# A change to a kernel

A Trainium2 kernel in Tile. Each change is traced through the code before it is run; then its result is given, and at the end why.

## The inputs

From the reference program:

~~~python
D_MODEL = 2048
BATCH = 1
SEQ = 256
DEPTH = 1
GRID_W = 64
CTX_LEN = 256
LRU_WIDTH = D_MODEL // 2
LRU_HEADS = 8
LRU_HEAD_DIM = LRU_WIDTH // LRU_HEADS
LRU_C = 8.0
CONV_W = 4
CONV_LEFT = 2
SGU_WIDTH = D_MODEL // 2
SGU_GROUPS = 8
SGU_GROUP_DIM = SGU_WIDTH // SGU_GROUPS
CHUNK = 128
ROWS_PER_CHUNK = CHUNK // GRID_W
MIX_WIDTH = LRU_WIDTH + SGU_WIDTH
IN_WIDTH = 2 * LRU_WIDTH + 2 * SGU_WIDTH
PEER_HEADS = 8
PEER_NKEYS = 128
PEER_EXPERTS = PEER_NKEYS * PEER_NKEYS
PEER_QDIM = 256
PEER_HALF = PEER_QDIM // 2
PEER_TOPK = 16
PEER_BLOCK = 128
N_MOD = 6
EPS = 1e-6
kernel_name = "hybrid_rglru_sgu_peer_prefix_dit"
_drawn_inputs = setup_inputs
def setup_inputs(seed: int = 0) -> dict:
    key = jax.random.key(seed)
    ks = jax.random.split(key, 32)
    f32 = jnp.float32
    D = D_MODEL
    def nrm(k, shape, scale):
        return jax.random.normal(k, shape, f32) * scale
    u_a = jax.random.uniform(ks[14], (DEPTH, 2, LRU_WIDTH), f32, 0.9, 0.999)
    s_a = u_a ** (1.0 / LRU_C)
    lru_lambda = jnp.log(s_a) - jnp.log1p(-s_a)
    return {
        "x": nrm(ks[0], (BATCH, SEQ, D), 1.0),
        "c": nrm(ks[1], (BATCH, D), 1.0),
        "ctx": nrm(ks[2], (BATCH, CTX_LEN, D), 1.0),
        "c_ctx": nrm(ks[3], (D,), 1.0),
        "w_mod": nrm(ks[4], (DEPTH, D, N_MOD * D), D ** -0.5),
        "b_mod": nrm(ks[5], (DEPTH, N_MOD * D), 0.02),
        "norm1_g": 1.0 + nrm(ks[6], (DEPTH, D), 0.02),
        "norm2_g": 1.0 + nrm(ks[7], (DEPTH, D), 0.02),
        "w_in": nrm(ks[8], (DEPTH, D, IN_WIDTH), D ** -0.5),
        "conv_w": nrm(ks[9], (DEPTH, CONV_W, LRU_WIDTH), CONV_W ** -0.5),
        "conv_b": nrm(ks[10], (DEPTH, LRU_WIDTH), 0.02),
        "lru_wa": nrm(ks[11], (DEPTH, 2, LRU_HEADS, LRU_HEAD_DIM, LRU_HEAD_DIM), LRU_HEAD_DIM ** -0.5),
        "lru_ba": nrm(ks[12], (DEPTH, 2, LRU_WIDTH), 0.02),
        "lru_wx": nrm(ks[13], (DEPTH, 2, LRU_HEADS, LRU_HEAD_DIM, LRU_HEAD_DIM), LRU_HEAD_DIM ** -0.5),
        "lru_bx": nrm(ks[15], (DEPTH, 2, LRU_WIDTH), 0.02),
        "lru_lambda": lru_lambda,
        "sgu_w": nrm(ks[16], (DEPTH, SGU_GROUPS, CHUNK, CHUNK), CHUNK ** -0.5),
        "sgu_b": nrm(ks[17], (DEPTH, SGU_GROUPS, CHUNK), 0.02),
        "w_out": nrm(ks[18], (DEPTH, MIX_WIDTH, D), MIX_WIDTH ** -0.5),
        "peer_wq": nrm(ks[19], (DEPTH, D, PEER_HEADS * PEER_QDIM), D ** -0.5),
        "peer_k1": nrm(ks[20], (DEPTH, PEER_HEADS, PEER_NKEYS, PEER_HALF), PEER_HALF ** -0.5),
        "peer_k2": nrm(ks[21], (DEPTH, PEER_HEADS, PEER_NKEYS, PEER_HALF), PEER_HALF ** -0.5),
        "peer_u": nrm(ks[22], (DEPTH, PEER_EXPERTS, D), D ** -0.5),
        "peer_v": nrm(ks[23], (DEPTH, PEER_EXPERTS, D), PEER_HEADS ** -0.5),
        "final_g": 1.0 + nrm(ks[24], (D,), 0.02),
    }
def setup_inputs(seed=0):
    import zlib
    import numpy as np
    out = dict(_drawn_inputs(seed))
    spreads = {}
    factors = {'norm1_g': 2.949,
     'norm2_g': 6.639,
     'lru_ba': 8.0,
     'lru_bx': 8.0,
     'sgu_b': 8.0,
     'final_g': 2.917}
    for name, (base, spread) in spreads.items():
        noise = np.random.default_rng([zlib.crc32(name.encode()), seed]).standard_normal(out[name].shape)
        drawn = base * np.exp(spread * noise) if base else spread * noise
        out[name] = __import__('jax').numpy.asarray(drawn.astype(out[name].dtype))
    for name, factor in factors.items():
        out[name] = (out[name] * factor).astype(out[name].dtype)
    return out
~~~

## The kernel

This version passes the check below. Parts that the changes do not touch are left out, as marked.

~~~python
from contextlib import ExitStack
import concourse.bass as bass
import concourse.tile as tile
from concourse import mybir
from concourse._compat import with_exitstack
from concourse.masks import make_identity
F32 = mybir.dt.float32
F32R = mybir.dt.float32r
BF = mybir.dt.bfloat16
F16 = mybir.dt.float16
U32 = mybir.dt.uint32
AF = mybir.ActivationFunctionType
ALU = mybir.AluOpType
AX = mybir.AxisListType
P = 128
D = 2048
KD = D // P
T = 256
NH = 8
# ... lines 20 to 26 left out
N_RAW, N_HL = 4, 5
# ... lines 28 to 30 left out
O_RP = N_HL * D
N_R = O_RP + 9728
@with_exitstack
def layer_kernel(ctx: ExitStack, tc: tile.TileContext, I, out, dbg=None):
    nc = tc.nc
    V, S, G, TE = nc.vector, nc.scalar, nc.gpsimd, nc.tensor
    poolr = ctx.enter_context(tc.tile_pool(name="sr", bufs=1))
    poolf = ctx.enter_context(tc.tile_pool(name="sf", bufs=1))
    psum = ctx.enter_context(tc.tile_pool(name="ps", bufs=1, space=bass.MemoryType.PSUM))
# ... lines 40 to 44 left out
    ra = poolr.tile([P, N_R], F32R, name="ra")
    hnc = poolc.tile([P, 8192], F32R, name="hnc")
    pb = [psum.tile([P, 512], F32, name=f"bank{i}") for i in range(8)]
    def q_(off, n):
        assert O_Q + off + n <= N_F
        return fa[:, O_Q + off:O_Q + off + n]
    def r_(off, n):
        assert O_RP + off + n <= N_R
        return ra[:, O_RP + off:O_RP + off + n]
    sm_used = [0]
    def small(n):
        o = sm_used[0]
        sm_used[0] += n
        assert sm_used[0] <= N_SM
        return fa[:, o:o + n]
# ... lines 60 to 62 left out
    order = []
    pos = [0]
    loaded = set()
    def emit_load(i):
        if i < len(order):
            loaded.add(i)
            key, parts = order[i]
            base = O_RAW + (i % N_RAW) * D
# ... lines 71 to 78 stand in the diff
        return i, fa[:, O_RAW + (i % N_RAW) * D:O_RAW + (i % N_RAW + 1) * D]
    def done(i):
# ... lines 81 to 90 stand in the diff
    for q in range(4):
# ... lines 92 to 107 stand in the diff
        return I["peer_v"][i][:, c0:c1]
    for j in range(GRP):
        add("u", j)
    for r in range(NGRP):
        if r + 1 < NGRP:
            for j in range(GRP):
                add("u", (r + 1) * GRP + j)
        if r == NGRP - 2:
            for j in range(GRP):
                order.append((("va", r * GRP + j), [(0, 1536, v_cols(r * GRP + j, 0, 1536))]))
            for j in VB_ORDER:
                order.append((("vb", r * GRP + j),
                              [(q * 512, 512, v_cols(r * GRP + j + q, 1536, 2048)) for q in range(4)]))
        else:
            for j in range(GRP):
                add("v", r * GRP + j)
                if r == 0 and j % 2 == 1:
                    add("mD", j // 2)
    cols = small(264)
    S.dma_start(cols, I["cols"])
    ident = small(128)
    make_identity(nc, ident)
    iota_f = small(128)
    G.iota(iota_f, pattern=[[1, 128]], base=0, channel_multiplier=0,
           allow_small_or_imprecise_dtypes=True)
    iota_b = small(64).bitcast(BF)
    V.tensor_copy(iota_b, iota_f)
    sc0 = cols[:, 0:32]
    n1g, n2g = cols[:, 32:48], cols[:, 48:64]
    bm = cols[:, 64:160]
    cw, cb = cols[:, 160:192], cols[:, 192:200]
# ... lines 139 to 145 stand in the diff
    gA2 = small(16)
    ss = small(8)
    rs = small(8)
    cvec = small(16)
    tmp16 = [small(16) for _ in range(3)]
    lnA, lnB, lnC = small(16), small(16), small(16)
    fin = small(16)
    row_tmp = small(128)
    xl = q_(0, 4096).rearrange("p (t d) -> p t d", t=2)
# ... lines 155 to 161 stand in the diff
    HN_LO = (HNL_LO, HNC_LO)
    emit_load(0)
    emit_load(1)
    emit_load(2)
    emit_load(3)
    for t in range(2):
        S.dma_start(xl[:, t, :], I["x"][t])
    for t in range(2):
        S.dma_start(xc_[:, t, :], I["ctx"][t])
    def rstd(dst, sums, n, tmp):
        V.tensor_scalar(tmp, sums, 1.0 / n, EPS, op0=ALU.mult, op1=ALU.add)
# ... lines 173 to 180 stand in the diff
        la, lb, lc = tmp16
        V.tensor_scalar(lb, lam, -1.0, None, op0=ALU.mult)
        V.tensor_tensor(la, lam, lb, op=ALU.max)
        S.activation(la, la, AF.Exp, scale=-1.0)
        V.tensor_scalar(lc, la, 2.0, None, op0=ALU.add)
        V.reciprocal(lc, lc)
        V.tensor_tensor(la, la, lc, op=ALU.mult)
        V.tensor_tensor(lc, la, la, op=ALU.mult)
        V.tensor_scalar(cvec, lc, 1.0 / 19.0, 1.0 / 17.0, op0=ALU.mult, op1=ALU.add)
        for q in (15, 13, 11, 9, 7, 5, 3, 1):
            V.tensor_tensor(cvec, cvec, lc, op=ALU.mult)
            V.tensor_scalar(cvec, cvec, 1.0 / q, None, op0=ALU.add)
        V.tensor_tensor(cvec, cvec, la, op=ALU.mult)
        V.tensor_scalar(lb, lb, 0.0, None, op0=ALU.max)
        V.scalar_tensor_tensor(cvec, cvec, 2.0, lb, op0=ALU.mult, op1=ALU.add)
        V.tensor_scalar(cvec, cvec, -8.0, None, op0=ALU.mult)
    hl_n = [0]
    pending = []
    def split(i, raw, widths=(1024, 1024)):
        parts = []
        def half(w, c):
            o = (hl_n[0] % N_HL) * D
            hl_n[0] += 1
            h, l, x = ra[:, o:o + w], ra[:, o + 1024:o + 1024 + w], raw[:, c:c + w]
            S.activation(h, x, AF.Copy)
            V.tensor_tensor(l, x, h.bitcast(F32), op=ALU.subtract)
            parts.append((h, l))
        def rest():
            half(widths[1], widths[0])
            done(i)
        assert not pending
# ... lines 212 to 217 stand in the diff
    def mm3(dst, wh, wl, mh, ml, first, last, skip=False):
        TE.matmul(dst, wh, mh, start=first, stop=False, skip_group_check=skip)
        TE.matmul(dst, wh, ml, start=False, stop=False, skip_group_check=skip)
        TE.matmul(dst, wl, mh, start=False, stop=last, skip_group_check=skip)
# ... lines 222 to 239 stand in the diff
    def new_segment(bank):
# ... lines 241 to 251 stand in the diff
                            bm[:, 16 * m + j0:16 * m + j1].unsqueeze(2).to_broadcast([P, j1 - j0, 2]),
                            op=ALU.add)
        V.scalar_tensor_tensor(gA[:, j0:j1, :], mod1[:, 1, j0:j1, :], 1.0,
                               n1g[:, j0:j1].unsqueeze(2).to_broadcast([P, j1 - j0, 2]),
# ... lines 256 to 262 stand in the diff
                o = (2 * c + t) * P
                TE.transpose(b[:, o:o + P], src[:, t, k * P:(k + 1) * P], ident)
        for c in range(2):
            o = slice(c * T, (c + 1) * T)
            S.activation(f[:, o], b[:, o], AF.Identity, scale=gA[:, k, c:c + 1], bias=mod1[:, 0, k, c:c + 1])
            V.tensor_copy(HN_HI[c][:, ks], f[:, o])
# ... lines 269 to 291 stand in the diff
                             MSB[0:2, g * 512 + b * P:g * 512 + (b + 1) * P], ident[0:2, 0:2])
        both = bank[:, 0:32].rearrange("p (a m y) -> p m y a", a=2, m=2)
        for m in range(2):
            V.tensor_reduce(mod1[:, m, 4 * q:4 * q + 4, :].rearrange("p b c -> p (b c)"), both[:, m],
                            axis=AX.X, op=ALU.add)
        finish_mod1(4 * q, 4 * q + 4)
    ready = []
    def ahead():
# ... lines 300 to 314 stand in the diff
        yield
        q, tmp = slice(2 * c, 2 * c + 2), ss[:, 4 + 2 * c:6 + 2 * c]
        V.tensor_scalar(tmp, ss[:, q], 1.0 / D, EPS, op0=ALU.mult, op1=ALU.add)
        S.activation(tmp, tmp, AF.Sqrt)
        yield
        V.reciprocal(rs[:, q], tmp)
        for t in range(2):
            S.activation(src[:, t, :], src[:, t, :], AF.Copy, scale=rs[:, 2 * c + t:2 * c + t + 1])
# ... lines 323 to 329 stand in the diff
            k = 4 * (q - 1)
            if q == 0:
                if i in (1, 2, 3):
                    run(nx)
                if i in (2, 3, 4):
                    run(nctx)
# ... lines 336 to 363 stand in the diff
            hn_tile(k + 2)
# ... lines 365 to 372 stand in the diff
    XC = q_(6144, 4096).rearrange("p (h t) -> p h t", h=NH)
    for q in range(3):
# ... lines 375 to 381 stand in the diff
            V.scalar_tensor_tensor(o, xp[:, :, q:q + 256], cw[:, 8 * q + h:8 * q + h + 1], o,
# ... lines 383 to 400 stand in the diff
    fb = poolb.tile([P, 8192], F32, name="fb")
    AA = fb[:, 0:2048].rearrange("p (d h t) -> p d h t", d=2, h=2)
    RR = fb[:, 2048:4096].rearrange("p (d h t) -> p d h t", d=2, h=2)
    II = fb[:, 4096:6144].rearrange("p (d h t) -> p d h t", d=2, h=2)
    YL = fb[:, 6144:8192].rearrange("p (h t) -> p h t", h=NH)
    A2S = [q_(o, D).rearrange("p (d h t) -> p d h t", d=2, h=2) for o in (10240, 10240, 0, 0)]
    UG = q_(0, D).rearrange("p (g t) -> p g t", g=NH)
    LW = q_(2048, D)
    LWV = LW.rearrange("p (g d h j) -> p g d h j", g=2, d=2, h=4)
    GATE = q_(2048, D).rearrange("p (h t) -> p h t", h=NH)
# ... lines 411 to 466 stand in the diff
        for a in range(2):
            k = 2 * i + a
            for t in range(2):
                ts_ = slice(k * T + t * P, k * T + (t + 1) * P)
                for n in range(2):
                    ns = slice(n * 512, (n + 1) * 512)
# ... lines 473 to 488 stand in the diff
        for t in range(2):
            for n in range(2):
                S.activation(VG[:, t, n * 512:(n + 1) * 512], pb[2 * t + n], AF.Gelu_apprx_tanh)
    v3 = VGf.rearrange("p (g c) -> p g c", c=P)
    def layer_norm():
        V.tensor_reduce(lnA, v3, axis=AX.X, op=ALU.add)
        V.tensor_scalar(lnA, lnA, 1.0 / P, None, op0=ALU.mult)
        V.tensor_tensor(v3, v3, lnA.unsqueeze(2).to_broadcast([P, 16, P]), op=ALU.subtract)
        yield
        sq = YS.rearrange("p g t -> p (g t)")
        S.activation(sq, VGf, AF.Square)
        yield
        V.tensor_reduce(lnB, sq.rearrange("p (g c) -> p g c", c=P), axis=AX.X, op=ALU.add)
        rstd(lnC, lnB, P, lnB)
        yield
        V.tensor_tensor(v3, v3, lnC.unsqueeze(2).to_broadcast([P, 16, P]), op=ALU.mult)
        yield
    def branch(banks, dst, step):
        for i in range(8):
            ahead()
            cur = ready.pop(0)
            for a in range(2):
                k = 2 * i + a
                for h in range(NH):
                    hs = slice(h * P, (h + 1) * P)
                    mm3(banks[h // 2][:, (h % 2) * T:(h % 2 + 1) * T], cur[a][0][:, hs], cur[a][1][:, hs],
# ... lines 515 to 523 stand in the diff
                         AF.Gelu_apprx_tanh)
# ... lines 525 to 539 stand in the diff
    wst = wsg[:, 0:1024].rearrange("p (g t) -> p g t", g=NH)
    bsr = wsg[:, 1024:2048].rearrange("p (g t) -> p g t", g=NH)
    mb = [pb[5], pb[6], pb[7], pb[5]]
    YR_HI = r_(0, 4096).rearrange("p (k t) -> p k t", k=16)
# ... lines 544 to 550 stand in the diff
            TE.matmul(mb[g // 2][:, o + n * P:o + (n + 1) * P], VG[:, n, g * P:(g + 1) * P], wst[:, g, :],
                      start=g % 2 == 0 and n == 0, stop=True, skip_group_check=True)
    def mixed(g):
        o = (g % 2) * T
        V.tensor_tensor(YS[:, g, :].rearrange("p (n t) -> p n t", n=2),
                        mb[g // 2][:, o:o + T].rearrange("p (n t) -> p n t", n=2),
                        bsr[:, g:g + 1, :].to_broadcast([P, 2, P]), op=ALU.add)
    def parts_of(y, k0, n):
        ks = slice(k0, k0 + n)
# ... lines 560 to 566 stand in the diff
        if i == 4:
            for t in range(2):
                G.dma_start(XR[:, t, :], I["x"][t])
            V.tensor_tensor(YL, YL, GATE, op=ALU.mult)
        if i == 3:
            for g in range(6):
                mix(g)
        if i == 4:
            for g in range(6):
                mixed(g)
            G.dma_start(BROW, I["b_gate"])
        if i == 5:
            for g in (6, 7):
                mix(g)
        if i == 6:
            for g in (6, 7):
# ... lines 583 to 598 stand in the diff
        TE.transpose(bank[0:16, 0:P], cols16, ident)
        S.activation(row_tmp[0:16, :], bank[0:16, 0:P], AF.Copy)
        d = dram.tile([16, P], F32, name=name)
        G.dma_start(d, row_tmp[0:16, :])
        return d
    branch(pb[0:4], UG, step_u)
    tap("yl", YL)
    def wo_mm(i, t, n, w):
        ts_ = slice(t * P, (t + 1) * P)
        ns = slice((n % 2) * 512, (n % 2 + 1) * 512)
        wh, wl = w[n // 2]
        mm3(pb[4 * t + n], YR_HI[:, i, ts_], YR_LO[:, i, ts_], wh[:, ns], wl[:, ns], i == 0, i == 15)
    for i in range(14):
        ahead()
        cur = ready.pop(0)
        if i in (1, 2):
            gs = slice(4 * i - 4, 4 * i)
            V.tensor_tensor(YS[:, gs, :], YS[:, gs, :], UG[:, gs, :], op=ALU.mult)
            parts_of(YS[:, gs, :], 4 + 4 * i, 4)
        for q in range(2):
            for t in (1, 0):
# ... lines 620 to 625 stand in the diff
    V.tensor_tensor(modl[:, 16:48], modl[:, 16:48], bm[:, 48:80], op=ALU.add)
    V.scalar_tensor_tensor(gA2, modl[:, 32:48], 1.0, n2g, op0=ALU.add, op1=ALU.mult)
    S.activation(fin[:, 15:16], ident[:, 0:1], AF.Sqrt)
    dg = [small(128), small(128)]
    for t in (1, 0):
        for n in range(4):
            for i in range(2):
                wo_mm(14 + i, t, n, last2[i])
            sl = slice(n * 512, (n + 1) * 512)
            V.tensor_tensor(XN[:, t, sl], pb[4 * t + n], M2ROW[:, sl], op=ALU.mult)
            (G if t else V).tensor_tensor(X1[:, t, sl], XN[:, t, sl], XR[:, t, sl], op=ALU.add)
            S.activation(XN[:, t, sl], X1[:, t, sl], AF.Square, accum_out=fin[:, 4 * t + n:4 * t + n + 1])
            if t == 0 and n > 1:
# ... lines 639 to 641 left out
                V.tensor_scalar(dg[u], ident, rs[:, u:u + 1], None, op0=ALU.mult)
    tap("ys", YS)
    tap("x1", X1)
    x1d = dram.tile([P, 4096], F32, name="x1d")
    G.dma_start(x1d, fb[:, 4096:8192])
    KY = q_(8192, 2048)
    G.dma_start(KY[:, 0:1024], I["k1t"])
    G.dma_start(KY[:, 1024:2048], I["k2t"])
    HH = r_(0, 4096).rearrange("p (k t) -> p k t", k=KD)
    HL = r_(4096, 4096).rearrange("p (k t) -> p k t", k=KD)
    HF = [q_(256 * i, 256) for i in range(4)]
    def norm2(k):
        b = pb[4 + k % 4]
        f = HF[k % 4]
        for t in (1, 0):
            TE.matmul(b[:, t * P:(t + 1) * P], X1[:, t, k * P:(k + 1) * P], dg[t],
                      start=t == 1, stop=True, skip_group_check=True)
        S.activation(f, b[:, 0:T], AF.Identity, scale=gA2[:, k:k + 1], bias=modl[:, 16 + k:17 + k])
        V.tensor_copy(HH[:, k, :], f)
        V.tensor_tensor(HL[:, k, :], f, HH[:, k, :].bitcast(F32), op=ALU.subtract)
    QT = q_(0, 4096).rearrange("p (q t) -> p q t", q=16)
    SS = q_(4096, 4096).rearrange("p (t q n) -> p t q n", t=2, q=16)
    uq = {}
    def prep_u(n):
        i, raw = take(("u", n))
        uq[n] = split(i, raw)
# ... lines 668 to 678 left out
    def ahead2():
        if todo:
            ahead()
        elif tasks:
# ... lines 683 to 686 left out
            i, raw = take((f, n))
# ... lines 688 to 700 left out
    def scores(t, half, banks):
        for q4 in (2 * half, 2 * half + 1):
            bank = banks[q4 % 2]
# ... lines 704 to 708 left out
    def queries(half, step):
        for i in range(8):
            ahead2()
            cur = ready.pop(0)
            for a in range(2):
# ... lines 714 to 716 left out
                wh, wl = cur[a]
# ... lines 718 to 724 left out
        for q in range(4):
            src, dst = pb[4 * half + q].rearrange("p (a t) -> p a t", a=2), QT[:, 8 * half + 2 * q:8 * half + 2 * q + 2, :]
# ... lines 727 to 734 left out
    OH = [q_(12288 + 1024 * i, 1024) for i in range(2)]
# ... lines 736 to 756 left out
    def routing():
# ... lines 758 to 781 left out
        for t in range(2):
# ... lines 783 to 807 left out
            bank = pb[4]
# ... lines 809 to 820 left out
    TB = 8
# ... lines 822 to 834 left out
    def gate_weights(r):
        NB = T // TB
        cur = onehots(r, 0, OH[0])
        pend = None
        yield
        for b in range(NB):
            o2, gp = cur
            bank = pb[6 + b % 2].rearrange("p (t q i) -> p t q i", t=TB, q=2)
# ... lines 843 to 852 left out
            if b + 1 < NB:
                cur = onehots(r, b + 1, OH[(b + 1) % 2])
# ... lines 855 to 865 left out
    def u_step(n, prep, fill):
        parts = uq.pop(n)
        bank = pb[n % 4][:, 0:T]
# ... lines 869 to 880 left out
    def w_split(n, slot=None, early=False):
# ... lines 882 to 885 left out
        wh, wl = slot
        def part(t):
# ... lines 888 to 897 left out
    def v_mm(first, last, parts, w, banks, ts_=(0, 1), held=False):
        c = 0
        for vh, vl in parts:
            m = vh.shape[1] // 512
            for t in ts_:
                wt = slice(t * P, (t + 1) * P)
                for q in range(m):
                    sl = slice(q * 512, (q + 1) * 512)
                    mm3(banks[t][c + q], w[0][:, wt], w[1][:, wt], vh[:, sl], vl[:, sl], first, last)
# ... lines 907 to 909 left out
    def flush(r, banks, c0, qt=None):
        if qt is None:
            qt = [(q, t) for q in range(len(banks[0])) for t in range(2)]
        for q, t in qt:
            sl = slice(c0 + q * 512, c0 + (q + 1) * 512)
            bank = banks[t][q]
            if r == 0:
                if t == 0:
                    V.tensor_copy(YACC[:, t, sl], bank)
                else:
                    S.activation(YACC[:, t, sl], bank, AF.Copy)
            else:
                V.tensor_tensor(YACC[:, t, sl], bank, YACC[:, t, sl], op=ALU.add)
# ... lines 923 to 934 left out
    def query_step(i):
        if i < 2:
            scores(i, 0, pb[2 * i:2 * i + 2])
# ... lines 938 to 943 left out
    ahead()
# ... lines 945 to 947 left out
    for n in range(GRP):
        u_step(n, ahead2, route_fill)
        if n in (1, 2):
            scores(n - 1, 1, pb[2 + 2 * n:4 + 2 * n])
        if n == 2:
            tap("s", SS)
# ... lines 954 to 960 stand in the diff
            pass
        while late:
            late.pop(0)()
    def v_head(r, banks, steps=()):
        two = [vq.pop(r * GRP + j) for j in range(2)]
        for j in range(2):
            v_mm(j == 0, False, *two[j], banks, (0,), held=True)
# ... lines 968 to 970 left out
        for j in range(2):
            if j:
                ahead2()
            v_mm(j == 0, False, *two[j], banks, (1,))
    def last_chunk(t, n):
        sl = slice(n * 512, (n + 1) * 512)
        V.tensor_tensor(YACC[:, t, sl], pb[4 * t + n], M5ROW[:, sl], op=ALU.mult)
        V.tensor_tensor(X1[:, t, sl], YACC[:, t, sl], X1[:, t, sl], op=ALU.add)
        S.activation(r_(512 * n, 512), X1[:, t, sl], AF.Square, accum_out=fin[:, 4 * t + n:4 * t + n + 1])
        (V if t and n == 3 else G).tensor_tensor(YACC[:, t, sl], X1[:, t, sl], FG[:, sl], op=ALU.mult)
    def last_norm(t):
        tot, tmp = fin[:, 8 + t:9 + t], fin[:, 10 + t:11 + t]
        V.tensor_reduce(tot, fin[:, 4 * t:4 * t + 4], axis=AX.X, op=ALU.add)
        V.tensor_scalar(tmp, tot, 1.0 / D, EPS, op0=ALU.mult, op1=ALU.add)
        S.activation(tmp, tmp, AF.Sqrt)
        yield
        V.reciprocal(rs[:, 4 + t:5 + t], tmp)
        yield
        for n in range(4):
            sl = slice(n * 512, (n + 1) * 512)
            if n % 2:
                S.activation(X1[:, t, sl], YACC[:, t, sl], AF.Copy, scale=rs[:, 4 + t:5 + t])
            else:
                V.tensor_scalar(X1[:, t, sl], YACC[:, t, sl], rs[:, 4 + t:5 + t], None, op0=ALU.mult)
# ... lines 995 to 997 left out
    for r in range(NGRP):
        if r + 1 < NGRP:
            for j in range(GRP):
                u_step((r + 1) * GRP + j, ahead2, lambda: (next(gw, None), r == 0 and route_fill(2850)))
                if r == 0 and j == 10:
                    for _ in route:
                        pass
                if r == 1 and j == 0:
                    V.tensor_tensor(modl[:, 48:64], modl[:, 48:64], bm[:, 80:96], op=ALU.add)
# ... lines 1007 to 1014 stand in the diff
            G.dma_start(M5ROW, m5d.rearrange("a b -> (a b)").unsqueeze(0).to_broadcast([P, D]))
            S.activation(fin[:, 15:16], ident[:, 0:1], AF.Sqrt)
        if r != NGRP - 2:
            v_head(r, all8, (lambda: next(gw, None), lambda: finish_gates(gw)) if r == NGRP - 1 else ())
            for j in range(2, GRP if r < NGRP - 1 else GRP - 2):
# ... lines 1020 to 1024 left out
                if r == NGRP - 1 and j == 4:
                    G.dma_start(FG, I["final_g"][0:1, :].to_broadcast([P, D]))
                if r == NGRP - 1 and j in (10, 18):
                    t = (j - 10) // 8
                    V.tensor_tensor(YACC[:, t, :], YACC[:, t, :], M5ROW, op=ALU.mult)
# ... lines 1030 to 1032 left out
            else:
                last2 = [vq.pop(r * GRP + j) for j in (GRP - 2, GRP - 1)]
                norm0 = last_norm(0)
                for t in range(2):
                    for n in range(4):
                        for j in range(2):
                            parts, w = last2[j]
                            part = [z[:, (n % 2) * 512:(n % 2 + 1) * 512] for z in parts[n // 2]]
                            v_mm(False, j == 1, [part], w, ([pb[4 * t + n]],) * 2, (t,))
# ... lines 1042 to 1044 left out
                for _ in last_norm(1):
                    pass
        else:
            gw = gate_weights(NGRP - 1)
            next(gw)
            bka, bkb = (pb[0:3], pb[3:6]), (pb[0:1], pb[1:2])
# ... lines 1051 to 1069 left out
            for j in VB_ORDER:
                ahead2()
                parts = vq.pop(("b", r * GRP + j))
                for q in range(4):
                    sl = slice((q % 2) * 512, (q % 2 + 1) * 512)
# ... lines 1075 to 1080 left out
def layout(inputs):
    import numpy as np
    a = {k: np.asarray(v) for k, v in inputs.items()}
    def col(v):
        return np.ascontiguousarray(v.reshape(-1, P).T)
    wm = a["w_mod"][0]
# ... lines 1087 to 1098 stand in the diff
    lw = np.stack([wa, wx]).reshape(2, 2, 2, 4, P, P)
    o["lru_w"] = np.ascontiguousarray(lw.transpose(2, 4, 0, 1, 3, 5)).reshape(2, P, D)
    o["w_out"] = np.ascontiguousarray(a["w_out"][0]).reshape(16, P, D)
    o["wq"] = np.ascontiguousarray(
        a["peer_wq"][0].reshape(8, 2, P, 2, 1024).transpose(3, 0, 2, 1, 4)).reshape(16, P, D)
    o["sgu_wt"] = np.ascontiguousarray(a["sgu_w"][0].transpose(2, 0, 1)).reshape(P, 1024)
    o["sgu_b"] = np.ascontiguousarray(np.broadcast_to(a["sgu_b"][0].reshape(1, 1024), (P, 1024)))
    o["k1t"] = np.ascontiguousarray(a["peer_k1"][0].transpose(2, 0, 1)).reshape(P, 1024)
    o["k2t"] = np.ascontiguousarray(a["peer_k2"][0].transpose(2, 0, 1)).reshape(P, 1024)
    o["peer_u"] = np.ascontiguousarray(
        a["peer_u"][0].reshape(P, P, KD, P).transpose(0, 3, 2, 1)).reshape(P, P, D)
    o["peer_v"] = np.ascontiguousarray(a["peer_v"][0]).reshape(P, P, D)
    o["x"] = np.ascontiguousarray(a["x"][0]).reshape(2, P, D)
    o["ctx"] = np.ascontiguousarray(a["ctx"][0]).reshape(2, P, D)
    o["c"] = np.ascontiguousarray(a["c"]).reshape(1, D)
    o["c_ctx"] = np.ascontiguousarray(a["c_ctx"]).reshape(1, D)
    o["final_g"] = np.ascontiguousarray(a["final_g"]).reshape(1, D)
    cc = np.stack([col(a["c"][0]), col(a["c_ctx"])], axis=2).reshape(P, 32)
    o["cols"] = np.ascontiguousarray(np.concatenate([
# ... lines 1118 to 1121 left out
def kernel(**inputs):
# ... lines 1123 to 1129 left out
    args = {k[3:-5]: nc.dram_tensor(k, v.shape, _mybir.dt.from_np(v.dtype), kind="ExternalInput").ap()
            for k, v in arrays.items()}
    out = nc.dram_tensor("out_0_dram", (2, P, D), _mybir.dt.float32, kind="ExternalOutput").ap()
# ... lines 1133 to 1135 left out
    return r.results[0]["out_0_dram"].reshape(1, T, D)
~~~

## The check

Each version is built for the chip and then run in the instruction-level simulator with its race detector on. The run must end, and the outputs must be finite and agree with the reference within bounds. A version can fail by a data race, a semaphore race, a deadlock, NaN or inf, wrong values, a read of memory that it has not written, or a refusal by the build. The simulator fills memory that was never written with NaN and refuses most reads of bytes that still belong to an earlier tile. Tile gives a tile its slot at its first write; tiles of one tag take their slots in the order in which the code first writes them, while other ready work may be reordered; a deadlock over slots is found when the kernel is built. The race detector takes semaphore waits and drains, with what follows from them, as order. Queue order serves between TensorE's matmuls and transposes, except in the row-tile case below; on another engine it does not order a compute instruction's write after an earlier compute instruction's read, whatever the distance. It also counts as data races, when nothing orders them, two engines on one PSUM bank and 32-partition quadrant, reads included; two matmuls from different row tiles of one tiling mode into one bank and quadrant; and two Pool instructions in which different Q7 cores both read or both write the same 16 partitions, the cores being counted from each operand's start partition. A wait on an engine's compute instruction covers its earlier compute instructions. Most reads of SBUF or PSUM bytes last written under another tensor's name are refused, padding included.

## Change 1, to the kernel above

~~~diff
--- before.py
+++ after.py
@@ -71,8 +71,8 @@
             for o, n, src in parts:
                 nc.sync.dma_start(fa[:, base + o:base + o + n], src)
     def take(key):
-        if key[0] not in ("mC", "mD"):
-            mod_tiles("mD")
+        if key[0] not in ("mC", "mD", "mE"):
+            mod_tiles(("mD",))
         i = pos[0]
         assert order[i][0] == key and i in loaded, (order[i][0], key)
         pos[0] += 1
@@ -81,10 +81,11 @@
         emit_load(i + N_RAW)
     def one(key, src):
         order.append((key, [(0, D, src)]))
-    src_of = {"x1": lambda i: I["w_x"][0, i], "x2": lambda i: I["w_x"][1, i],
+    src_of = {"xa": lambda i: I["w_xa"][i], "xc": lambda i: I["w_xc"][i],
               "wv": lambda i: I["w_in"][2, i], "wg": lambda i: I["w_in"][0, i],
               "wu": lambda i: I["w_in"][1, i], "wo": lambda i: I["w_out"][i],
-              "mA": lambda i: I["wm_a"][i], "mC": lambda i: I["wm_c"][i], "mD": lambda i: I["wm_d"][i],
+              "mA": lambda i: I["wm_a"][i], "mC": lambda i: I["wm_c"][i], "mD": lambda i: I["wm_d"][1, i],
+              "mE": lambda i: I["wm_d"][0, i],
               "wq": lambda i: I["wq"][i], "u": lambda i: I["peer_u"][i], "v": lambda i: I["peer_v"][i]}
     def add(name, i):
         one((name, i), src_of[name](i))
@@ -92,16 +93,18 @@
         for i in range(8):
             add("mA", 8 * q + i)
             if i == 4:
-                add("x1", q)
-    bi = 0
-    for nm, mods in (("x2", (0, 0, 3, 3)), ("wv", (3, 3, 0, 2, 2, 2, 1, 2)), ("wg", (2, 1, 0, 2, 2, 1, 2, 2)),
-                     ("wu", (1, 2, 2, 2, 2, 2, 1, 2)), ("wo", (1,) + 15 * (0,))):
-        for i in range(len(mods)):
+                add("xa", q)
+            elif i == 6:
+                order.append((("xb", q), [(0, 1024, I["w_xb"][q])]))
+    count = {"C": 0, "E": 0}
+    for nm, mods in (("xc", ". ."), ("wv", "CCC CEEE CE CC CC C C C"), ("wg", "CC C C C . CC C C"),
+                     ("wu", "E CCC CC C C C C EC"), ("wo", "C E EE E . E E E E E E . . . . .")):
+        for i, kinds in enumerate(mods.split()):
             add(nm, i)
-            for _ in range(mods[i]):
-                add("mC", bi)
-                bi += 1
-    assert bi == 48
+            for z in kinds.strip("."):
+                add("m" + z, count[z])
+                count[z] += 1
+    assert count == {"C": 32, "E": 16}, count
     for i in range(16):
         add("wq", i)
     def v_cols(i, c0, c1):
@@ -139,7 +142,7 @@
     ba, bx, lam = cols[:, 200:216], cols[:, 216:232], cols[:, 232:248]
     sc = small(32)
     scv = sc.rearrange("p (k c) -> p k c", c=2)
-    s5 = small(80).rearrange("p (k c) -> p k c", c=5)
+    s3 = small(48).rearrange("p (k c) -> p k c", c=3)
     mod1 = small(64).rearrange("p (m j c) -> p m j c", m=2, c=2)
     gA = small(32).rearrange("p (j c) -> p j c", c=2)
     modl = small(64)
@@ -155,7 +158,7 @@
     xc_ = q_(4096, 4096).rearrange("p (t d) -> p t d", t=2)
     MSB = q_(8192, D)
     HNF = [q_(10240 + 512 * i, 512) for i in range(3)]
-    MACC, MROWS = q_(14336, 512), q_(12288, D)
+    MACC, MROWS, SL = q_(14336, 512), q_(8192, D), q_(12288, D)
     HNL_HI, HNL_LO = r_(0, 4096), r_(4096, 4096)
     HNC_HI, HNC_LO = hnc[:, 0:4096], hnc[:, 4096:8192]
     HN_HI = (HNL_HI, HNC_HI)
@@ -173,8 +176,8 @@
         S.activation(tmp, tmp, AF.Sqrt)
         V.reciprocal(dst, tmp)
     S.activation(sc, sc0, AF.Silu)
-    V.memset(s5, 0.0)
-    V.tensor_copy(s5[:, :, 2], scv[:, :, 0])
+    V.memset(s3, 0.0)
+    V.tensor_copy(s3[:, :, 1], scv[:, :, 0])
     S.activation(fin[:, 15:16], ident[:, 0:1], AF.Sqrt)
     SQJ = hnc[:, 0:D]
     def softplus():
@@ -212,6 +215,14 @@
         half(widths[0], 0)
         pending.append(rest)
         return parts
+    def split_half(i, raw):
+        o = (hl_n[0] % N_HL) * D
+        hl_n[0] += 1
+        h, l, x = ra[:, o:o + 1024], ra[:, o + 1024:o + 2048], raw[:, 0:1024]
+        S.activation(h, x, AF.Copy)
+        V.tensor_tensor(l, x, h.bitcast(F32), op=ALU.subtract)
+        done(i)
+        return h, l
     def behind():
         if pending:
             pending.pop()()
@@ -222,18 +233,20 @@
     def dot(dst, w, s, junk):
         V.scalar_tensor_tensor(junk, w, 1.0, s, op0=ALU.mult, op1=ALU.mult, accum_out=dst)
     seg = []
-    def mod_tiles(kind, most=16):
+    def mod_tiles(kinds, most=16):
         for _ in range(most):
-            if pos[0] == len(order) or order[pos[0]][0][0] != kind:
+            if pos[0] == len(order) or order[pos[0]][0][0] not in kinds:
                 return
-            j = order[pos[0]][0][1]
+            kind, j = order[pos[0]][0]
             i, w = take((kind, j))
-            if kind == "mD":
-                dot(modl[:, 48 + j:49 + j], w, SL5, w)
+            if kind != "mC":
+                o = 48 if kind == "mD" else 32
+                dot(modl[:, o + j:o + j + 1], w, SL, w)
             else:
+                assert seg
                 m, k = j // 16, j % 16
                 for n in range(4):
-                    TE.matmul(seg[0][32 * n:32 * n + 3, :], s5[:, k, 2 - m:5 - m], w[:, n * 512:(n + 1) * 512],
+                    TE.matmul(seg[0][32 * n:32 * n + 2, :], s3[:, k, 1 - m:3 - m], w[:, n * 512:(n + 1) * 512],
                               start=seg[1], stop=True, skip_group_check=True)
                 seg[1] = False
             done(i)
@@ -241,11 +254,12 @@
         seg[:] = [bank, True]
     def end_segment(first=False):
         for n in range(4):
-            part = slice(32 * n, 32 * n + 3)
+            part = slice(32 * n, 32 * n + 2)
             if first:
                 V.tensor_copy(MACC[part, :], seg[0][part, :])
             else:
                 V.tensor_tensor(MACC[part, :], seg[0][part, :], MACC[part, :], op=ALU.add)
+        seg.clear()
     def finish_mod1(j0, j1):
         for m in range(2):
             V.tensor_tensor(mod1[:, m, j0:j1, :], mod1[:, m, j0:j1, :],
@@ -256,7 +270,7 @@
                                op0=ALU.add, op1=ALU.mult)
     def hn_tile(k):
         f = HNF[k % 3]
-        b = pb[4 + k % 2]
+        b = pb[4]
         ks = slice(k * T, (k + 1) * T)
         for c, src in ((0, xl), (1, xc_)):
             for t in range(2):
@@ -269,23 +283,27 @@
             V.tensor_tensor(HN_LO[c][:, ks], f[:, o], HN_HI[c][:, ks].bitcast(F32), op=ALU.subtract)
     def x_mm(w, a, k, banks):
         ks = slice(k * T, (k + 1) * T)
-        wh, wl = (z.rearrange("p (a n) -> p a n", a=2) for z in w[a // 2])
-        for h in range(4):
-            hs = slice(h * P, (h + 1) * P)
+        n = len(banks) * P
+        for h, bank in enumerate(banks):
+            hs = slice(a * n + h * P, a * n + (h + 1) * P)
             for c in range(2):
-                mm3(banks[h][:, c * T:(c + 1) * T], wh[:, a % 2, hs], wl[:, a % 2, hs],
-                    HN_HI[c][:, ks], HN_LO[c][:, ks], k == 0 and c == 0, k == 15, skip=True)
+                mm3(bank[:, c * T:(c + 1) * T], w[0][:, hs], w[1][:, hs], HN_HI[c][:, ks], HN_LO[c][:, ks],
+                    k == 0 and c == 0, k == 15, skip=True)
     def mod_ctl(q, i):
         ib, wb = take(("mA", 8 * q + i))
         for g in range(4):
-            TE.matmul(pb[6 + q % 2][32 * g:32 * g + 2, :], scv[:, 2 * i + g // 2, :], wb[:, g * 512:(g + 1) * 512],
+            TE.matmul(pb[6][32 * g:32 * g + 2, :], scv[:, 2 * i + g // 2, :], wb[:, g * 512:(g + 1) * 512],
                       start=i == 0, stop=i == 7, skip_group_check=True)
         done(ib)
-    def mod_rows(q):
+    def mod_rows():
         for g in range(4):
-            S.activation(MSB[0:2, g * 512:(g + 1) * 512], pb[6 + q % 2][32 * g:32 * g + 2, :], AF.Copy)
+            dst, src = MSB[0:2, g * 512:(g + 1) * 512], pb[6][32 * g:32 * g + 2, :]
+            if g % 2:
+                V.tensor_copy(dst, src)
+            else:
+                S.activation(dst, src, AF.Copy)
     def mod_cols(q):
-        bank = pb[6 + q % 2]
+        bank = pb[4]
         for g in range(4):
             for b in range(4):
                 TE.transpose(bank[:, 8 * g + 2 * b:8 * g + 2 * b + 2],
@@ -300,15 +318,19 @@
         if todo:
             i, raw = take(todo.pop(0))
             ready.append(split(i, raw))
-    todo = [(nm, i) for nm in ("x1", "x2") for i in range(4)]
+    todo = [("xc", i) for i in range(2)]
     todo += [(nm, i) for nm in ("wv", "wg", "wu") for i in range(8)]
     todo += [(nm, i) for nm in ("wo", "wq") for i in range(16)]
-    def x1_mm(p):
-        x_mm(xw[p // 4], p % 4, p, pb[0:4])
-    def x1_ahead():
-        ahead()
+    HBANK = [pb[b] for b in (0, 1, 2, 3, 5, 7, 4, 6)]
+    def xa_mm(p):
+        x_mm(xa[p // 4][p % 4 // 2], p % 2, p, HBANK[0:4])
+    def xb_mm(p):
+        x_mm(xb[p // 4], p % 4, p, HBANK[4:6])
+    def xa_ahead(q):
+        xa.append(split(*take(("xa", q))))
         behind()
-        xw.append(ready[-1])
+    def xb_ahead(q):
+        xb.append(split_half(*take(("xb", q))))
     def norm1(src, c):
         for t in range(2):
             S.activation(SQJ, src[:, t, :], AF.Square, accum_out=ss[:, 2 * c + t:2 * c + t + 1])
@@ -323,7 +345,7 @@
     def run(gen):
         next(gen, None)
     nx, nctx = norm1(xl, 0), norm1(xc_, 1)
-    xw = []
+    xa, xb = [], []
     for q in range(4):
         for i in range(8):
             mod_ctl(q, i)
@@ -336,28 +358,34 @@
                 if i == 6:
                     softplus()
             elif i == 0:
-                mod_rows(q - 1)
-            elif i == 1:
                 mod_cols(q - 1)
             elif i == 2:
                 hn_tile(k)
                 hn_tile(k + 1)
             elif i == 3:
                 hn_tile(k + 2)
-                x1_mm(k)
+                xa_mm(k)
             elif i == 4:
                 hn_tile(k + 3)
-                x1_mm(k + 1)
+                xa_mm(k + 1)
+                xb_mm(k)
+            elif i < 7:
+                if q < 3:
+                    xa_mm(k + i - 3)
+                xb_mm(k + i - 4)
             elif q < 3:
-                if i < 7:
-                    x1_mm(k + i - 3)
+                xb_mm(k + 3)
             if i == 4:
-                x1_ahead()
-    mod_rows(3)
-    x1_mm(10)
+                xa_ahead(q)
+            elif i == 6:
+                xb_ahead(q)
+            elif i == 7:
+                mod_rows()
+    xa_mm(10)
     mod_cols(3)
-    x1_mm(11)
+    xa_mm(11)
     hn_tile(12)
+    xb_mm(11)
     hn_tile(13)
     for k in range(12, 16):
         if k < 14:
@@ -365,8 +393,10 @@
         if k == 13:
             ahead()
             behind()
-        x1_mm(k)
-    del ready[0:4]
+        xa_mm(k)
+        xb_mm(k)
+    V.memset(SL[:, 0:1], 0.0)
+    G.dma_start(SL, I["c"][0:1, :].to_broadcast([P, D]))
     tap("mod1", mod1)
     tap("cvec", cvec)
     XPAD = [q_(518 * i, 518).rearrange("p (c t) -> p c t", c=2) for i in range(3)]
@@ -375,7 +405,7 @@
         V.memset(XPAD[q], 0.0)
     def conv(h):
         xp = XPAD[h % 3]
-        S.activation(xp[:, :, 2:258], pb[h].rearrange("p (c t) -> p c t", c=2), AF.Copy)
+        S.activation(xp[:, :, 2:258], HBANK[h].rearrange("p (c t) -> p c t", c=2), AF.Copy)
         o = XC[:, h, :].rearrange("p (c t) -> p c t", c=2)
         V.tensor_scalar(o, xp[:, :, 0:256], cw[:, h:h + 1], cb[:, h:h + 1], op0=ALU.mult, op1=ALU.add)
         for q in range(1, 4):
@@ -383,18 +413,21 @@
                                    op0=ALU.mult, op1=ALU.add)
     ahead()
     behind()
-    for i in range(4):
+    for i in range(2):
         ahead()
         cur = ready.pop(0)
-        for a in range(4):
-            x_mm(cur, a, 4 * i + a, pb[4:8])
-            if a == 1:
+        for a in range(8):
+            x_mm(cur[a // 4], a % 4, 8 * i + a, HBANK[6:8])
+            if a == 3:
                 behind()
-                conv(3 - i)
-                if i == 0:
+            if a % 2 and (i == 0 or a < 4):
+                conv((3, 2, 1, 0, 4, 5)[4 * i + a // 2])
+                if i == 0 and a == 1:
                     new_segment(pb[3])
-            if a == 3 or a > 0 and i > 0:
-                mod_tiles("mC", 3 if a == 3 else 1)
+                    S.activation(SL, SL, AF.Silu)
+            if a > 2 or i > 0:
+                mod_tiles(("mC", "mE"), 1)
+        mod_tiles(("mC", "mE"))
     end_segment(True)
     early.close()
     poolb = ctx.enter_context(tc.tile_pool(name="sb", bufs=1))
@@ -411,56 +444,57 @@
     VGf = q_(4096, D)
     VG = VGf.rearrange("p (t c) -> p t c", t=2)
     YS = q_(10240, D).rearrange("p (g t) -> p g t", g=NH)
-    def lru_gates(b):
-        for hh in range(2):
-            h = 2 * b + hh
-            for g in range(2):
-                for d in range(2):
-                    bank = ((pb[6], pb[7], pb[4]) if b < 2 else pb[0:3])[(4 * hh + 2 * g + d) % 3]
-                    TE.matmul(bank, LWV[:, g, d, h % 4, :], XC[:, h, :], start=True, stop=True)
-                    dst = (RR if g == 0 else II)[:, d, hh, :]
-                    bias = (ba if g == 0 else bx)[:, 8 * d + h:8 * d + h + 1]
-                    S.activation(dst, bank, AF.Sigmoid, bias=bias)
-        if b == 1:
+    def lru_gates(b, hh):
+        h = 2 * b + hh
+        for g in range(2):
+            for d in range(2):
+                bank = ((pb[6], pb[7], pb[4]) if b < 2 else pb[0:3])[(4 * hh + 2 * g + d) % 3]
+                TE.matmul(bank, LWV[:, g, d, h % 4, :], XC[:, h, :], start=True, stop=True)
+                dst = (RR if g == 0 else II)[:, d, hh, :]
+                bias = (ba if g == 0 else bx)[:, 8 * d + h:8 * d + h + 1]
+                S.activation(dst, bank, AF.Sigmoid, bias=bias)
+        if h == 3:
             G.dma_start(LW, I["lru_w"][1])
+    def scans(b, hh):
+        a, bb = AA[:, 0, hh, :], II[:, 0, hh, :]
+        V.tensor_tensor_scan(bb[:, 256:512], a[:, 256:512], bb[:, 256:512], 0.0, op0=ALU.mult, op1=ALU.add)
+        V.tensor_tensor_scan(bb[:, 0:256], a[:, 0:256], bb[:, 0:256], bb[:, 511:512], op0=ALU.mult, op1=ALU.add)
+        a, bb = AA[:, 1, hh, :], II[:, 1, hh, :]
+        V.tensor_tensor_scan(bb[:, 511:255:-1], a[:, 511:255:-1], bb[:, 511:255:-1], 0.0,
+                             op0=ALU.mult, op1=ALU.add)
+        lat_r = slice(255, None, -1)
+        V.tensor_tensor_scan(bb[:, lat_r], a[:, lat_r], bb[:, lat_r], bb[:, 256:257], op0=ALU.mult, op1=ALU.add)
+        V.tensor_tensor(YL[:, 2 * b + hh, :], II[:, 0, hh, 0:256], bb[:, 0:256], op=ALU.add)
     def lru():
         for b in range(4):
-            lru_gates(b)
+            for hh in range(2):
+                lru_gates(b, hh)
+                yield
             A2 = A2S[b]
-            yield
             for d in range(2):
                 for hh in range(2):
                     h = 2 * b + hh
                     cv = cvec[:, 8 * d + h:8 * d + h + 1]
                     S.activation(AA[:, d, hh, :], RR[:, d, hh, :], AF.Exp, scale=cv)
                     S.activation(RR[:, d, hh, :], RR[:, d, hh, :], AF.Tanh, scale=cv)
-            for d in range(2):
                 V.tensor_tensor(II[:, d], II[:, d], XC[:, 2 * b:2 * b + 2, :], op=ALU.mult)
+                yield
+            V.tensor_tensor(A2, AA, AA, op=ALU.mult)
             yield
-            V.tensor_tensor(A2, AA, AA, op=ALU.mult)
             V.scalar_tensor_tensor(RR, A2, 1.0, RR, op0=ALU.add, op1=ALU.mult)
             yield
             S.activation(RR, RR, AF.Sqrt, scale=-1.0)
             S.activation(fin[:, 15:16], ident[:, 0:1], AF.Sigmoid)
             yield
             V.tensor_tensor(II, II, RR, op=ALU.mult)
+            yield
             for hh in range(2):
-                a, bb = AA[:, 0, hh, :], II[:, 0, hh, :]
-                V.tensor_tensor_scan(bb[:, 256:512], a[:, 256:512], bb[:, 256:512], 0.0,
-                                     op0=ALU.mult, op1=ALU.add)
-                V.tensor_tensor_scan(bb[:, 0:256], a[:, 0:256], bb[:, 0:256], bb[:, 511:512],
-                                     op0=ALU.mult, op1=ALU.add)
-                a, bb = AA[:, 1, hh, :], II[:, 1, hh, :]
-                V.tensor_tensor_scan(bb[:, 511:255:-1], a[:, 511:255:-1], bb[:, 511:255:-1], 0.0,
-                                     op0=ALU.mult, op1=ALU.add)
-                lat_r = slice(255, None, -1)
-                V.tensor_tensor_scan(bb[:, lat_r], a[:, lat_r], bb[:, lat_r], bb[:, 256:257],
-                                     op0=ALU.mult, op1=ALU.add)
-                V.tensor_tensor(YL[:, 2 * b + hh, :], II[:, 0, hh, 0:256], bb[:, 0:256], op=ALU.add)
-            yield
+                scans(b, hh)
+                yield
     G.dma_start(LW, I["lru_w"][0])
     S.activation(fin[:, 15:16], ident[:, 0:1], AF.Sigmoid)
     scan = lru()
+    new_segment(pb[5])
     for i in range(8):
         ahead()
         cur = ready.pop(0)
@@ -473,16 +507,13 @@
                     mm3(pb[2 * t + n], HNL_HI[:, ts_], HNL_LO[:, ts_], cur[a][0][:, ns], cur[a][1][:, ns],
                         k == 0, k == 15)
             behind()
-            mod_tiles("mC", 1)
+            if i > 0:
+                run(scan)
+            mod_tiles(("mC", "mE"), 1)
         if i == 0:
-            for h in (6, 7, 5):
-                conv(h)
-            new_segment(pb[5])
-        elif i == 1:
-            conv(4)
-        mod_tiles("mC")
-        if i > 0:
-            run(scan)
+            conv(6)
+            conv(7)
+        mod_tiles(("mC", "mE"))
     end_segment()
     tap("xc", XC)
     def gelu_v():
@@ -515,9 +546,10 @@
                         HNL_HI[:, k * T:(k + 1) * T], HNL_LO[:, k * T:(k + 1) * T],
                         k == 0 and h % 2 == 0, k == 15, skip=True)
                 behind()
+                run(scan)
                 if i:
-                    mod_tiles("mC", 1)
-            mod_tiles("mC")
+                    mod_tiles(("mC", "mE"), 1)
+            mod_tiles(("mC", "mE"))
             step(i)
         for q in range(4):
             S.activation(dst[:, 2 * q:2 * q + 2, :], banks[q].rearrange("p (h t) -> p h t", h=2),
@@ -525,15 +557,14 @@
     norm_v = layer_norm()
     gelu_v()
     run(scan)
+    run(scan)
     def step_g(i):
-        if i == 0:
-            new_segment(pb[3])
-        elif i == 7:
+        if i == 7:
             end_segment()
             new_segment(pb[4])
-        run(scan)
         if i >= 1:
             run(norm_v)
+    new_segment(pb[3])
     branch(pb[4:8], GATE, step_g)
     tap("gate", GATE)
     wsg = q_(6144, D)
@@ -544,7 +575,7 @@
     YR_LO = r_(4096, 4096).rearrange("p (k t) -> p k t", k=16)
     XR = fb[:, 0:4096].rearrange("p (t d) -> p t d", t=2)
     X1 = fb[:, 4096:8192].rearrange("p (t d) -> p t d", t=2)
-    M2ROW, BROW = q_(4096, D), q_(8192, D)[0:1, :]
+    M2ROW, BROW = q_(4096, D), q_(2048, D)[0:1, :]
     def mix(g):
         o = (g % 2) * T
         for n in range(2):
@@ -560,7 +591,6 @@
         S.activation(YR_HI[:, ks, :], y, AF.Copy)
         V.tensor_tensor(YR_LO[:, ks, :], y, YR_HI[:, ks, :].bitcast(F32), op=ALU.subtract)
     def step_u(i):
-        run(scan)
         if i == 0:
             G.dma_start(wsg[:, 0:1024], I["sgu_wt"])
             G.dma_start(wsg[:, 1024:2048], I["sgu_b"])
@@ -583,16 +613,16 @@
                 mixed(g)
             end_segment()
             for n in range(4):
-                S.activation(MROWS[0:3, n * 512:(n + 1) * 512], MACC[32 * n:32 * n + 3, :], AF.Copy)
+                S.activation(MROWS[0:2, n * 512:(n + 1) * 512], MACC[32 * n:32 * n + 2, :], AF.Copy)
             V.tensor_tensor(BROW, BROW, MROWS[0:1, :], op=ALU.add)
             d = dram.tile([1, D], F32, name="m2d")
             G.dma_start(d, BROW)
             G.dma_start(M2ROW, d.to_broadcast([P, D]))
         if i == 7:
             for j in range(16):
-                TE.transpose(pb[6][:, 3 * j:3 * j + 3], MROWS[0:3, j * P:(j + 1) * P], ident[0:3, 0:3])
-            V.tensor_copy(modl[:, 0:48].rearrange("p (m j) -> p j m", m=3),
-                          pb[6][:, 0:48].rearrange("p (j m) -> p j m", m=3))
+                TE.transpose(pb[6][:, 2 * j:2 * j + 2], MROWS[0:2, j * P:(j + 1) * P], ident[0:2, 0:2])
+            V.tensor_copy(modl[:, 0:32].rearrange("p (m j) -> p j m", m=2),
+                          pb[6][:, 0:32].rearrange("p (j m) -> p j m", m=2))
         if i in (5, 6):
             parts_of(YL[:, 4 * i - 20:4 * i - 16, :], 4 * i - 20, 4)
     def row_to_dram(cols16, name, bank):
@@ -620,6 +650,7 @@
                 for n in (2 * q, 2 * q + 1):
                     wo_mm(i, t, n, cur)
             behind()
+        mod_tiles(("mC", "mE"))
     ahead()
     last2 = [ready.pop(0), ready.pop(0)]
     XN = q_(6144, 4096).rearrange("p (t d) -> p t d", t=2)
@@ -954,7 +985,7 @@
     while not routed[0]:
         next(route)
     all8 = (pb[0:4], pb[4:8])
-    SL5, M5ROW = q_(12288, D), fb[:, 6144:8192]
+    M5ROW = fb[:, 6144:8192]
     FG = q_(12288, D)
     def finish_gates(gw):
         for _ in gw:
@@ -1007,8 +1038,8 @@
                     m5d = row_to_dram(modl[:, 48:64], "m5d", pb[5])
             finish_gates(gw)
         if r == 0:
-            G.dma_start(SL5, I["c"][0:1, :].to_broadcast([P, D]))
-            S.activation(SL5, SL5, AF.Silu)
+            G.dma_start(SL, I["c"][0:1, :].to_broadcast([P, D]))
+            S.activation(SL, SL, AF.Silu)
         if r == NGRP - 1:
             X1 = fb[:, 0:4096].rearrange("p (t d) -> p t d", t=2)
             G.dma_start(fb[:, 0:4096], x1d)
@@ -1087,12 +1118,13 @@
     o = {}
     o["wm_a"] = np.ascontiguousarray(
         wm[:, 0:4096].reshape(8, 2, P, 2, 4, 512).transpose(4, 0, 2, 1, 3, 5)).reshape(32, P, D)
-    o["wm_c"] = np.ascontiguousarray(wm[:, 4096:10240].reshape(16, P, 3, D).transpose(2, 0, 1, 3)).reshape(48, P, D)
-    o["wm_d"] = np.ascontiguousarray(wm[:, 10240:].T).reshape(16, P, D)
+    o["wm_c"] = np.ascontiguousarray(wm[:, 4096:8192].reshape(16, P, 2, D).transpose(2, 0, 1, 3)).reshape(32, P, D)
+    o["wm_d"] = np.ascontiguousarray(wm[:, 8192:].T).reshape(2, 16, P, D)
     o["b_gate"] = np.ascontiguousarray(a["b_mod"][0][4096:6144]).reshape(1, D)
     wi = a["w_in"][0]
-    o["w_x"] = np.ascontiguousarray(
-        wi[:, 0:1024].reshape(4, 4, P, 2, 512).transpose(3, 0, 2, 1, 4)).reshape(2, 4, P, D)
+    for nm, c0, c1, n in (("w_xa", 0, 512, 4), ("w_xb", 512, 768, 4), ("w_xc", 768, 1024, 2)):
+        o[nm] = np.ascontiguousarray(
+            wi[:, c0:c1].reshape(n, 16 // n, P, c1 - c0).transpose(0, 2, 1, 3)).reshape(n, P, -1)
     o["w_in"] = np.ascontiguousarray(
         wi[:, 1024:].reshape(8, 2, P, 3, 1024).transpose(3, 0, 2, 1, 4)).reshape(3, 8, P, D)
     wa, wx = a["lru_wa"][0], a["lru_wx"][0]
~~~

### Trace

1. Hunks in order.
- `take`: mE exempt, tuple kinds.
- `src_of`/order: x split into xa, xb, xc; C and E tokens placed.
- `s5` becomes `s3`, 48 columns.
- `SL` at q 12288..14336; `MROWS` moves to 8192..10240.
- `split_half`: one hl slot.
- `mod_tiles`: mE dots into modl 32..47, mC on 2 rows; `end_segment` clears seg.
- `hn_tile` and `mod_cols` on pb[4]; `mod_ctl` on pb[6]; `mod_rows` split over S and V.
- `x_mm` per bank list; `HBANK` = 0,1,2,3,5,7,4,6.
- x loop of 2×8, conv reordered, SL load and Silu.
- `lru` cut finer, runs moved; `BROW` to q 2048; `mod_tiles` in the wo loop; `SL5` becomes `SL`.
- `layout`: wm_c, wm_d, w_xa, w_xb, w_xc.

2. Do the tokens meet `assert count == {"C": 32, "E": 16}`? wv, 8 tokens: C 3+1+1+2+2+1+1+1 = 12, E 3+1 = 4. wg, 8 tokens: C 9. wu, 8 tokens: C 3+2+1+1+1+1+1 = 10, E 2. wo, 16 tokens: C 1, E 1+2+1+6 = 10. Sums: 32 and 16. The assertion holds.

3. Does each take find its key? Per q the order is mA0..4, xa, mA5, mA6, xb, mA7; the loop calls `mod_ctl` each i, `xa_ahead` at the end of i=4 and `xb_ahead` at the end of i=6. It matches. xc0 is taken at k=13 and xc1 after that loop; both carry ".".
- x loop i=0 takes wv0; calls at a=3..7 take CCC. i=1 takes wv1, then CEEE at a=0..3. The fourth needs the load emitted by wv1's `done` (four positions earlier); `if a == 3: behind()` precedes `mod_tiles` in the same trip.
- Later a full `mod_tiles(("mC", "mE"))` ends each trip of wv, both branches and wo, so `ahead` never meets a stray C or E. wo2 EE falls in wo trip 0, wo10 E in trip 8.

4. Is seg set for every mC? In the x loop, pb[3] is set at i=0 a=1, and the first C comes at a=3. wv has pb[5] set before its loop. Branch g has pb[3] set before it. At step 7 pb[4] is set. wo0's C is taken in branch u trip 6, before `step_u(6)` ends the segment; trip 7 takes only E. `assert seg` never fires.

5. hl slots (5), in program order. xa0: 0,1; xb0: 2; xa1: 3,4; xb1: 0; xa2: 1,2; xb2: 3; xa3: 4,0; xb3: 1. Does a split overwrite weights still needed?
- xb1 (q=1, i=6) takes slot 0, whose k=0,1 were used at i=3,4.
- xa2 (q=2, i=4) takes 1 and 2: k=2,3 of xa used at q=1 i=5,6; `xb_mm(3)` at q=1 i=7.
- xa3 takes 4 and 0: xa 6,7 and xb 4..7 ended in q=2. xb3 takes 1: xa 8,9 done at q=3 i=3,4.
- xc0 at k=13 takes 2 and 3: xa 10,11 and `xb_mm(11)` stand before that loop. xc1 takes 4,0 after k=15.
- wv0 takes 1, and slot 2 at the a=3 `behind`, just after xc0's first half was last used (a=0..3). wv1 takes 3, then 4 after xc1's a=3. wv2 takes 0 after xc1 ended.
No live slot is lost.

6. Weights and indices. xa is [4, P, 4·512]; a half holds two k tiles, and `xa[p // 4][p % 4 // 2], p % 2` selects column a·512+h·128. xb is [4, P, 1024] with a=p%4 and step 256. xc is [2, P, 8·256], read as `cur[a // 4], a % 4`. Heads 0–3, 4–5, 6–7 fit columns 0:512, 512:768, 768:1024. hn tiles 8..11 exist before `xa_mm(10)`, and hn 12, 13 before the last loop. These agree.

7. PSUM banks. xb holds pb[5] and pb[7] while `mod_ctl` uses pb[6] and hn/mod_cols use pb[4]. xc starts pb[4] and pb[6] only after the last hn tile. Convs run 3,2,1,0 (i=0), 4,5 (i=1), then 6,7 in wv trip 0. pb[3] becomes the segment after `conv(3)`; pb[5] after `conv(4)`. Does a gate hit pb[4] or pb[6] before conv 6 and 7? No: `if i > 0: run(scan)`. In `mod_rows` S and V read pb[6] in different quadrants (g even/odd), and PSUM conflicts are per bank and quadrant in the Trainium skill's PSUM page, so that pair is harmless.

8. lru pacing. One b has 10 yields: gates 2, d 2, A2, RR, sqrt, II, scans 2. wv gives 14 runs: b0, and b1's first four. Two runs after `gelu_v` do b1's A2 and RR. Branch g gives runs 17..32, branch u the rest to 40.
- Gates of b0 and b1 (runs 1,2,11,12) lie in wv, with pb[6], pb[7], pb[4] free. b2 gates are runs 21,22 and b3's are 31,32, in branch g with pb[0:3], after `gelu_v` read them.
- Is LW overwritten by GATE too early? Run 32 is the last a of trip 7; GATE is written after the loop. It is exact but ordered. The second LW load follows run 12.
- A2S[1] shares 10240 with YS: used at runs 15,16; `sq` comes at step_g(2). A2S[3] at 0 is used at 35,36, before UG.
- Run 40 ends trip 3 of branch u; `YL *= GATE` and the XR load over AA/RR come at step 4.

9. Moved regions. wsg at 6144 covers XC heads 0–3, finished with b1. MROWS covers XC heads 4–7, last read at run 34 (trip 0), written at step 6; MSB ended with `mod_cols(3)`. BROW over GATE is loaded at step 4 after the multiply. XN covers MROWS only after the transposes at step 7. SL at 12288 clashes with neither YS (ends 12288) nor MACC (14336); OH reuses it after wo. SL is written by memset and DMA under `fa` before `Silu` and before the first E.

10. Modulation values. m=0 takes `s3[:, k, 1:3]` = (c, 0), m=1 takes (0, c): rows 0 and 1 are mods 2 and 3. wm_d index 0 is columns 8192:10240, mod 4, into modl 32..47; index 1 is mod 5. Step 7 copies only modl 0..31, so early E results survive; the bias `bm[:, 48:80]` covers mods 3 and 4 after wo, when 16 E are done. The mod-4 sum changes from a matmul to VectorE's fp32 accumulator; could that shift routing? VectorE computes in fp32, as the skill gives, so only rounding differs; near ties stay a small risk.

11. Builder legality: partition starts are 0/32/64/96, and V copies from PSUM have one PSUM input. Input declaration is partly left out, but the printed part is driven by array keys.

12. Forecast: no fault was found. The riskiest access is GATE over LW, closed by b3's gates being runs 31 and 32 inside branch g. What remains is rounding near routing ties and the unseen lines; a pass is expected.

Verdict before the run: it passes the check (chance of passing: 88 in 100).

### Result

The version read memory that it had not written, or went out of bounds.

~~~text
RuntimeError: Attempt to read data for sbuf tensor ra_72 (id: 7) accessed memory that's uninitialized
~~~

## Trying a fix

The message says that bytes of `ra` were read before any write; its cut text names no instruction. The change removed `elif i == 1:` when `mod_cols(q - 1)` moved to `i == 0`, so `i == 1` now enters `elif i < 7:`, meant for 5 and 6. At q = 1, k = 0, it calls `xa_mm(k + i - 3)`, that is `xa_mm(-2)`, before any `hn_tile`. Its `ks` is -512 to -256 of 4096, hence columns 3584 to 3840 of `HNL_HI` in `ra`, tile 14, unwritten. `xb_mm(-3)` follows. Later quarters would add tiles twice: `xa_mm(2)` and `xb_mm(1)` at q = 2, `xb_mm(5)` at q = 3. The repair is to leave `i == 1` without products. Narrowing the range alone would drop it into `elif q < 3:`, so an empty arm ahead of both is needed.

~~~diff
--- before.py
+++ after.py
@@ -370,4 +370,6 @@
                 xa_mm(k + 1)
                 xb_mm(k)
+            elif i == 1:
+                pass
             elif i < 7:
                 if q < 3:
~~~

With `i == 1` idle, only 5 and 6 reach the range arm and only 7 the last one. `xa_mm` and `xb_mm` then each run once for tiles 0 to 15, after their `hn_tile` and weight split. No slot, bank or load is added. The early stop hid everything later: the moved regions, the paced `lru` and the mod-4 dot products with their rounding near routing ties. A recount of those found no fault, so a pass is likely. Chance of passing: 88 in 100.

The patched version passed the check.

The pass confirms that an idle trip 1 removes the unwritten read. The repair gives up only the unwanted products, and no other printed place needs the same mend. It cures the fault, though the version was not run on a chip. The run did not test the double sums of later quarters separately. The cause's "an empty arm ahead of both is needed" is too strong: limiting the range to 5 and 6 and the last arm to 7 would do as well.

## Why change 1 failed

The deciding rule is the check's own: memory must be written before it is read. In the code each product of tile k must follow `hn_tile(k)` and enter the sum once. Before the change, `elif i == 1:` took trip 1 for `mod_cols(q - 1)` and so kept it out of the product arms. Python raises no error for the negative index, since `xa[-2 // 4]` is `xa[-1]`, then the only entry.

A chip would be harmed (not run). The garbage of q = 1 is dropped when k = 0 starts the banks with `start`, as the Trainium skill's PSUM page describes. The repeated products of q = 2 and q = 3 come after that start, so they are added twice into heads 0 to 5.

The trace in hindsight. No step executed i = 1 of the merged chain. Step 6 checked weight columns and that "hn tiles 8..11 exist before `xa_mm(10)`", but not the indices that `elif i < 7` passes at i = 1, for which its "These agree" is false. Step 1 reduced the hunk to banks and did not record that `elif i == 1:` was removed. Evaluating the chain at q = 1, i = 1 shows the fault; everything needed is printed.

Step 5 rests on the same gap. "k=2,3 of xa used at q=1 i=5,6" misses `xa_mm(2)` at q = 2, i = 1, and "xb 4..7 ended in q=2" is false because `xb_mm(5)` runs at q = 3, i = 1. The slots survive until i = 4, so its conclusion that no slot is lost stands, but each product should occur once and that was not counted. Step 12's expectation of a pass is therefore wrong. The patched version's pass bears out the trace's view that nothing else in the change fails the check.

To carry over. When a change removes one branch of an if/elif chain and turns a later one into a range test, evaluate the chain for every loop index, the removed one first. Check that computed tile indices are not negative, since Python wraps a negative list index silently, and that each k occurs once.
